# A change to a kernel

A Trainium2 kernel in raw Bass. Each change is traced through the code before it is run; then its result is given, and at the end why.

## The inputs

From the reference program:

~~~python
D_MODEL = 1024
BATCH = 1
SEQ = 256
DEPTH = 1
DEC_BATCH = 8
DEC_SEQ = 4
PAST_LEN = 1024
PAGE_SIZE = 128
MIX_W = D_MODEL
POOL_W = MIX_W // 2
POOL_WINDOWS = (2, 4, 8, 16)
N_POOL_GROUPS = 4
POOL_GW = POOL_W // N_POOL_GROUPS
POOL_STATE = 15
ATT_W = MIX_W - POOL_W
HEAD_DIM = 128
N_HEADS = ATT_W // HEAD_DIM
IDX_HEADS = 8
IDX_DIM = 64
TOPK_MAX = 256
ROPE_THETA = 10000.0
Q_BLOCK = 128
N_KEYS = 128
N_EXPERTS = N_KEYS * N_KEYS
PEER_HEADS = 8
PEER_TOPK = 16
PEER_QDIM = 256
PEER_HALF = PEER_QDIM // 2
PEER_BLOCK = 128
EPS = 1e-6
SPLIT_SIZES = (POOL_W, N_HEADS * HEAD_DIM, HEAD_DIM, HEAD_DIM, IDX_HEADS * IDX_DIM, IDX_DIM, IDX_HEADS)
IN_W = POOL_W + N_HEADS * HEAD_DIM + 2 * HEAD_DIM + IDX_HEADS * IDX_DIM + IDX_DIM + IDX_HEADS
kernel_name = "hybrid_pool_dsa_peer_step"
_drawn_inputs = setup_inputs
def setup_inputs(seed: int = 0) -> dict:
    key = jax.random.key(seed)
    ks = jax.random.split(key, 24)
    f32 = jnp.float32
    n_pages = PAST_LEN // PAGE_SIZE
    n_used = DEC_BATCH * n_pages
    n_pool = (n_used * 5 + 3) // 4
    nrm = lambda k, shape, s: jax.random.normal(k, shape, f32) * s
    perm = jax.random.permutation(ks[0], n_pool)[:n_used]
    return {
        "x_prompt": nrm(ks[1], (BATCH, SEQ, D_MODEL), 1.0),
        "x_sample": nrm(ks[2], (DEC_BATCH, DEC_SEQ, D_MODEL), 1.0),
        "cache_k": nrm(ks[3], (DEPTH, n_pool, PAGE_SIZE, HEAD_DIM), 1.0),
        "cache_v": nrm(ks[4], (DEPTH, n_pool, PAGE_SIZE, HEAD_DIM), 1.0),
        "cache_ik": nrm(ks[5], (DEPTH, n_pool, PAGE_SIZE, IDX_DIM), 1.0),
        "state_pool": nrm(ks[6], (DEPTH, DEC_BATCH, POOL_STATE, POOL_W), 1.0),
        "page_table": perm.reshape(DEC_BATCH, n_pages).astype(jnp.int32),
        "norm1_g": 1.0 + nrm(ks[7], (DEPTH, D_MODEL), 0.02),
        "w_in": nrm(ks[8], (DEPTH, D_MODEL, IN_W), D_MODEL ** -0.5),
        "q_norm_g": 1.0 + nrm(ks[9], (DEPTH, HEAD_DIM), 0.02),
        "k_norm_g": 1.0 + nrm(ks[10], (DEPTH, HEAD_DIM), 0.02),
        "w_pool": nrm(ks[11], (DEPTH, N_POOL_GROUPS, POOL_GW, POOL_GW), POOL_GW ** -0.5),
        "pool_scale": 1.0 + nrm(ks[12], (DEPTH, POOL_W), 0.1),
        "w_o": nrm(ks[13], (DEPTH, MIX_W, D_MODEL), MIX_W ** -0.5),
        "norm2_g": 1.0 + nrm(ks[14], (DEPTH, D_MODEL), 0.02),
        "w_pq": nrm(ks[15], (DEPTH, D_MODEL, PEER_HEADS * PEER_QDIM), D_MODEL ** -0.5),
        "sub_keys": nrm(ks[16], (DEPTH, PEER_HEADS, 2, N_KEYS, PEER_HALF), PEER_HALF ** -0.5),
        "expert_u": nrm(ks[17], (DEPTH, N_EXPERTS, D_MODEL), D_MODEL ** -0.5),
        "expert_v": nrm(ks[18], (DEPTH, N_EXPERTS, D_MODEL), 0.35),
    }
def setup_inputs(seed=0):
    import zlib
    import numpy as np
    out = dict(_drawn_inputs(seed))
    spreads = {}
    factors = {'q_norm_g': 5.968, 'norm2_g': 2.8}
    for name, (base, spread) in spreads.items():
        noise = np.random.default_rng([zlib.crc32(name.encode()), seed]).standard_normal(out[name].shape)
        drawn = base * np.exp(spread * noise) if base else spread * noise
        out[name] = __import__('jax').numpy.asarray(drawn.astype(out[name].dtype))
    for name, factor in factors.items():
        out[name] = (out[name] * factor).astype(out[name].dtype)
    return out
~~~

## The kernel

This version passes the check below. Parts that the changes do not touch are left out, as marked.

~~~python
from contextlib import ExitStack
import numpy as np
import concourse.bass as bass
from concourse import mybir
ALU = mybir.AluOpType
ACT = mybir.ActivationFunctionType
AX = mybir.AxisListType.X
F32 = mybir.dt.float32
F32R = mybir.dt.float32r
BF16 = mybir.dt.bfloat16
I32 = mybir.dt.int32
U32 = mybir.dt.uint32
P = 128
BANK = 512
EPS = 1e-6
THETA = 10000.0
NEG = -1e30
TAKEN = -3e38
WINDOWS = (2, 4, 8, 16)
def shape_constants(SEQ, DB, DS, PAST, NH, HD, IH, ID, NST):
    NT = SEQ + DB * DS
    pos = np.concatenate([np.arange(SEQ), np.tile(PAST + np.arange(DS), DB)]).astype(np.float32)
    tabs = []
    for dim in (HD, ID):
        half = dim // 2
        inv = (np.float32(THETA) ** (-np.arange(half, dtype=np.float32) / np.float32(half))).astype(np.float32)
        ang = pos[:, None] * inv[None, :]
        tabs += [np.cos(ang), np.sin(ang)]
    rope = np.concatenate(tabs, axis=1).astype(np.float32)
    NW = len(WINDOWS)
    band = np.zeros((SEQ, NW, SEQ), np.float32)
    band_state = np.zeros((DB * NST, NW, DB * DS), np.float32)
    band_new = np.zeros((DB * DS, NW, DB * DS), np.float32)
    for g, w in enumerate(WINDOWS):
        for t in range(SEQ):
            lo = max(0, t + 1 - w)
            band[lo:t + 1, g, t] = 1.0 / min(t + 1, w)
            band[t, g, t] -= 1.0
        for b in range(DB):
            for s in range(DS):
                for r in range(NST + s + 1 - w, NST + s + 1):
                    if r < NST:
                        band_state[b * NST + r, g, b * DS + s] = 1.0 / w
                    else:
# ... lines 45 to 51 stand in the diff
        for j in range(4):
            for h in range(IH):
                for s in range(DS):
# ... lines 55 to 60 stand in the diff
class Named(dict):
    def __init__(self, nc, ctx):
# ... lines 63 to 66 left out
def hybrid_kernel(nc, x_t, cache_kt, cache_v, cache_ikt, state_pool, page_table, gain_cols, head_gains,
# ... lines 68 to 71 left out
    DB, NPG = page_table.shape
    SEQ = k_prompt.shape[2]
    DS = k_sample.shape[2]
    D = x_t.shape[0] * x_t.shape[1]
    HD, PAGE = cache_kt.shape[2:]
    ID = cache_ikt.shape[2]
    NPOOL = cache_kt.shape[1]
    PAST = NPG * PAGE
    NST, PW = state_pool.shape[2:]
    NG = w_pool.shape[1]
    NH = (D - PW) // HD
    NK = keys_t.shape[2]
    RH = keys_t.shape[1] // 2
    IN_W = 4 * w_in_blocks.shape[3]
    ZQ = IN_W // 4
    IH = (IN_W - PW - NH * HD - 2 * HD - ID) // (ID + 1)
    TK = 16
    KC = D // P
    NS = DB * DS
    NT = SEQ + NS
    TILES = ((0, P), (P, P), (SEQ, NS))
    KEYS = PAST + DS
    KSEL_P = min(256, SEQ // 4)
    KSEL_S = min(256, KEYS // 4)
    SC = float(HD) ** -0.5
    RSLOTS = 2 * RH
# ... lines 98 to 106 left out
    psum = ctx.enter_context(nc.psum_tensor("psum", [P, 8, BANK], F32))
# ... lines 108 to 110 left out
    def at(name, off, shape, dt=F32):
        n = int(np.prod(shape[1:])) * (2 if dt == BF16 else 4)
        assert off * 4 + n <= WORDS * 4, (name, off, n, WORDS)
        high[0] = max(high[0], off * 4 + n)
        return nc.alloc_sbuf_tensor_at(name, shape, dt, offset=base + off * 4)
    cur = [0]
    def take(name, shape, dt=F32):
        n = (int(np.prod(shape[1:])) * (2 if dt == BF16 else 4) + 31) // 32 * 8
        t = at(name, cur[0], shape, dt)
        cur[0] += n
        return t
# ... lines 122 to 124 left out
    NU = NK
# ... lines 126 to 128 left out
    small = take("small", [P, 64])
# ... lines 130 to 144 left out
    cur[0] = W0
# ... lines 146 to 162 left out
    cur[0] = W0 + DB * NPG * HD
# ... lines 164 to 176 left out
    assert cur[0] <= Z0
    cur[0] = Z0
    z = take("z", [P, 3, IN_W])
    keysT = take("keysT", [P, RSLOTS, NK])
    A1 = cur[0]
    iqT = at("iqT", A1, [P, IH // 2, SEQ])
    ikT_p = at("ikT_p", A1 + IH // 2 * SEQ, [P, SEQ])
    sq2 = at("sq2", A1, [P, KC, NT])
# ... lines 185 to 188 left out
    assert cur[0] <= F0 + NK * NT
    cur[0] = F0 + NK * NT
    hT = at("hT", cur[0], [P, KC, NT])
# ... lines 192 to 209 stand in the diff
    rstd_b = take("rstd_b", [P, NT])
    ik_new = take("ik_new", [64, NS])
    w_fold = take("w_fold", [P, 2, NS])
    pnew = take("pnew", [P, 2, NS])
    assert cur[0] <= F0 + NK * NT + 10 * D
    cur[0] = F0 + NK * NT + 10 * D
# ... lines 216 to 221 left out
    assert cur[0] <= F0 + NK * NT + 10 * D + 2 * KC * NT
    cur[0] = F0 + NK * NT + 10 * D + 2 * KC * NT
# ... lines 224 to 230 stand in the diff
    cur[0] = T0
    cand = take("cand", [P, 2, 2, TK, TK])
    slots = take("slots", [P, 3, 3, RH, TK])
    picked = take("picked", [P, RH * TK, TK])
    assert cur[0] <= W0 + DB * NPG * HD
    hit = take("hit", [P, RH * TK, TK], BF16)
    cur[0] = Z0 + 2 * RSLOTS * NK
    sv = take("sv", [P, 3, RSLOTS, TK])
    fv = take("fv", [P, 3, RH, TK])
    q_rows = take("q_rows", [P, 2, P])
    assert cur[0] <= Z0 + 3 * IN_W
    cur[0] = D0
    si = take("si", [P, 3, RSLOTS, TK], U32)
    fi = take("fi", [P, 3, RH, TK], U32)
    q_tr = at("q_tr", F0 + 28 * SEQ, [P, 4, P])
    assert cur[0] <= F0 + NK * NT
    cur[0] = F0
# ... lines 248 to 269 left out
    cur[0] = H0
# ... lines 271 to 283 left out
    S = Named(nc, ctx)
# ... lines 285 to 357 left out
    def rs_copy(act, copy, q4):
        act.wait_ge(S["rs_psum"], 4 * q4 + 4)
        for t in range(2):
            a = copy(sr[:, t, 4 * q4:4 * q4 + 4, :].rearrange("p a b -> p (a b)"), psum[:, 4 + t, :])
        a.then_inc(S["rs_copied"], 1)
    with nc.Block() as block:
# ... lines 364 to 485 left out
        def _(pe):
# ... lines 487 to 512 left out
            for k in range(KC):
                pe.wait_ge(S["hT_ready"], k + 1)
                pe.wait_ge(S[f"w_in_in{k}"], 32)
                for j in range(4):
                    mm = pe.matmul(psum[32 * j:32 * j + 32, 0, 0:ZQ], hT[:, k, SEQ:NT],
                                   w_cols(j, k), start=(k == 0), stop=(k == KC - 1),
                                   tile_position=(0, 32 * j), skip_group_check=True)
# ... lines 520 to 527 left out
            def scores_s(g, q, keys, new, banks):
                for lo, w, bank in ((0, BANK, banks[0]), (BANK, BANK, banks[1]), (PAST, DS, banks[2])):
                    for j in range(4):
                        k = new(4 * g + j) if lo == PAST else keys(4 * g + j)[:, lo:lo + w]
                        mm = pe.matmul(psum[32 * j:32 * j + 32, bank, 0:w],
                                       q[:, 4 * g + j].rearrange("p h s -> p (h s)"), k, start=True, stop=True,
                                       skip_group_check=True, tile_position=(0, 32 * j))
                return mm
            z_prompt(2)
            pe.wait_ge(S["rstd_half"], 1)
# ... lines 538 to 557 left out
            for g in range(2):
                if g:
                    pe.wait_ge(S["idx_s_relu"], 1)
                scores_s(g, iq_s, lambda b: ikT[:, b, :], lambda b: ik_new[:, b * DS:(b + 1) * DS],
                         (0, 1, 2)).then_inc(S["idx_g_done"], 1)
                if g == 0:
# ... lines 564 to 573 stand in the diff
                n = P
                pe.wait_ge(S["rope_done"], t + 2)
# ... lines 576 to 584 left out
            pe.wait_ge(S["score_s_copied"], 1)
            prompt_heads(0)
            z_prompt(6)
            def prompt_idx(t):
# ... lines 589 to 591 left out
                for h in range(IH // 2):
                    for half in range(2):
                        rows = slice(ID * half, ID * (half + 1))
# ... lines 595 to 707 left out
            def rq(r, first=0, last=KC):
                if first == 0:
                    slice_in(KC + r)
                    if r == 1:
                        pe.wait_ge(S["log_s_copied"], 1)
                    if r >= 2:
                        pe.wait_ge(S["rq_copied"], r - 1)
                for k in range(first, last):
                    if r == 0:
                        pe.wait_ge(S["h2_ready"], k + 1)
                    mm = pe.matmul(psum[:, r % 2, 0:SEQ], w_slice[:, (KC + r) % SLICES, k, :], h2[:, k, 0:SEQ],
                                   start=(k == 0), stop=(k == KC - 1))
                if last == KC:
                    mm.then_inc(S["rq_psum"], 1)
            def rs(r):
                pe.wait_ge(S["rq_copied"], r + 1)
                if r == 0:
                    pe.wait_ge(S["keys_in"], 16)
                    pe.wait_ge(S["log_s_copied"], 2)
                q4 = r // 4
                if r % 4 == 0 and r >= 4:
                    pe.wait_ge(S["rs_copied"], q4)
                for t in range(2):
                    mm = pe.matmul(psum[:, 4 + t, (r % 4) * NK:(r % 4 + 1) * NK], q_ring[:, r % 2, t * P:(t + 1) * P],
                                   keysT[:, r, :], start=True, stop=True)
# ... lines 733 to 742 stand in the diff
                if g:
                    pe.wait_ge(S["sT_copied"], 1)
                for n in range(NPG):
                    tr(psum[:, 2 + n // 4, (n % 4) * P:(n % 4 + 1) * P], log_s[:, g, n * P:(n + 1) * P])
                tr(psum[0:NS, 6 + g, P:2 * P], pnew[:, g, :]).then_inc(S["sT_psum"], 1)
            def sample_values(g):
                pe.wait_ge(S["v_in"], 16 * DB * NPG)
                pe.wait_ge(S["sT_copied"], g + 1)
                for n in range(-1, NPG):
                    for j in range(4):
                        rows = slice(32 * j, 32 * j + 32)
                        a, b = ((pnewT[:, g, rows], z[0:NS, 2, O_V:O_V + HD]) if n < 0 else
                                ((probT_s, probT)[g][:, n, rows], v_cache[:, 4 * g + j, n, :]))
                        mm = pe.matmul(psum[rows, 6 + g, 0:HD], a, b, start=(n < 0), stop=(n == NPG - 1),
                                       tile_position=(0, 32 * j), skip_group_check=True)
                mm.then_inc(S["ys_psum"], 1)
            def sample_heads():
                for g in range(2):
                    pe.wait_ge(S["ys_rows_copied"], g + 1)
                    tr(psum[:, 2 + g, 0:P], ys_rows[:, g, :]).then_inc(S["ysT_psum"], 1)
            def sample_wo():
                pe.wait_ge(S["w_o_in"], 16 * KC)
                pe.wait_ge(S["ys_copied"], 2)
                for k in range(KC):
                    for j in range(4):
                        mm = pe.matmul(psum[32 * j:32 * j + 32, 6, 0:2 * P], catT[:, k, SEQ:NT],
                                       w_o_sb[:, 4 * (k // 4) + j, :, k % 4, :], start=(k == 0), stop=(k == KC - 1),
                                       tile_position=(0, 32 * j), skip_group_check=True)
                mm.then_inc(S["wo_s_psum"], 1)
            def sample_wo_t():
                pe.wait_ge(S["wo_rows_copied"], 1)
                for a in range(2):
                    mm = tr(psum[:, 7, a * P:(a + 1) * P], wo_rows[:, a, :])
                mm.then_inc(S["wo_sT_psum"], 1)
            def sample_ssq():
                pe.wait_ge(S["sq_summed"], 2)
                pe.matmul(psum[:, 2, 0:NS], ones[:, :], rstd_b[:, SEQ:NT], start=True, stop=True
                          ).then_inc(S["ssq_done"], 1)
# ... lines 781 to 813 stand in the diff
                for j in range(4):
                    slice_in(KC + RSLOTS + 4 * i + j)
                if i:
                    pe.wait_ge(S["rq_s_copied"], i)
                for k in range(KC):
                    for j in range(4):
                        mm = pe.matmul(psum[32 * j:32 * j + 32, 6, 0:P], h2[:, k, SEQ:NT], w_slice[:, j, k, :],
                                       start=(k == 0), stop=(k == KC - 1), tile_position=(0, 32 * j),
                                       skip_group_check=True)
# ... lines 823 to 828 left out
            def rs_s():
                pe.wait_ge(S["q_tr_copied"], 4)
                for j in range(4):
                    for i in range(4):
                        mm = pe.matmul(psum[32 * i:32 * i + 32, 0, j * NK:(j + 1) * NK],
                                       q_tr[:, i, 32 * j:32 * j + 32], keysT[:, 4 * i + j, :], start=True, stop=True,
                                       skip_group_check=True, tile_position=(0, 32 * i))
# ... lines 836 to 954 left out
        def _(act):
            def copy(out, in_):
                return act.activation(out, in_, ACT.Copy)
# ... lines 958 to 960 left out
            act.wait_ge(S["rstd_half"], 1)
            act.activation(rstd_a[:, 0:12], rstd_b[:, 0:12], ACT.Sqrt).then_inc(S["rstd_root"], 1)
            act.wait_ge(S["gains_in"], 16 * len(gain_loads))
            ik_loads(act, W_IK[0] + W_IK[1], W_IK[2])
            def head_root(i, n):
                act.wait_ge(S["head_var"], i + 1)
                act.activation(small[0:n, 16:16 + NH + 1], small[0:n, 8:8 + NH + 1], ACT.Sqrt
                               ).then_inc(S["head_root"], 1)
            def copy_z(i):
                t, j = UNITS[i]
                act.wait_ge(S["rstd_root"], 1)
                act.wait_ge(S["zp_done"], i + 1)
                act.activation(z[:, t, ZQ * j:ZQ * (j + 1)], psum[:, 4 + (i + 1) % 4, 0:ZQ], ACT.Copy,
# ... lines 974 to 981 stand in the diff
                copy(iqT[:, :, cols], psum[:, 2, :].rearrange("p (h t) -> p h t", h=IH // 2))
# ... lines 983 to 1001 left out
            copy(w_fold[:].rearrange("p a b -> p (a b)"), psum[:, 2, 0:2 * NS]).then_inc(S["w_fold_copied"], 1)
            head_root(1, P)
            relu_s(0)
# ... lines 1005 to 1012 stand in the diff
            copy_z(6)
            def idx_relu(t):
                act.wait_ge(S["idx_psum"], t + 1)
                out = (rel_p0, rel_p1)[t][:].rearrange("p h k -> p (h k)")
                rows = (psum[:, 5:7, :], psum[:, 0:4, :])[t].rearrange("p a b -> p (a b)")
                act.activation(out, rows, ACT.Relu).then_inc(S["idx_relu"], 1)
# ... lines 1019 to 1025 left out
            def prompt_exp(t):
# ... lines 1027 to 1030 left out
                for h in range(NH):
                    src = psum[:, 2, h * K:(h + 1) * K] if t == 0 else psum[:, h // 2, (h % 2) * K:(h % 2 + 1) * K]
                    a = act.activation(prob_p[:, h, 0:K], src,
                                       ACT.Exp, bias=small[:, 28 + 24 * t + h:29 + 24 * t + h], scale=SC,
                                       accum_out=small[:, 32 + 24 * t + h:33 + 24 * t + h])
                a.then_inc(S["p_exp"], 1)
            def copy_pT(t):
# ... lines 1038 to 1040 left out
                lo = 1 - t
                copy(probT[:, NH * lo:2 * NH, :].rearrange("p a b -> p (a b)"),
                     psum[:, 2 + lo:4, :].rearrange("p a b -> p (a b)")).then_inc(S["pT_copied"], 1)
# ... lines 1044 to 1057 left out
            for i, c in enumerate(CHUNKS):
                act.wait_ge(S["x1_prompt"], i + 1)
                act.activation(sq2[:, c, 0:SEQ], xT[:, c, 0:SEQ], ACT.Square).then_inc(S["sq2_ready"], 1)
            act.wait_ge(S["rstd_half"], 2)
# ... lines 1062 to 1067 stand in the diff
            def split_w(s, q, n, free=True):
                act.wait_ge(w_in_ring[s], 16 * q)
# ... lines 1070 to 1072 left out
            def copy_q(r):
                act.wait_ge(S["rq_psum"], r + 1)
                if r >= 2:
                    act.wait_ge(S["rs_psum"], r - 1)
                copy(q_ring[:, r % 2, :], psum[:, r % 2, 0:SEQ]).then_inc(S["rq_copied"], 1)
            def sample_exp(g):
                act.wait_ge(S["s_max"], g + 1)
                act.activation(log_s[:, g, :], log_s[:, g, :], ACT.Exp, bias=small[:, 42 + g:43 + g], scale=SC,
                               accum_out=small[:, 44 + g:45 + g]).then_inc(S["s_exp"], 1)
# ... lines 1082 to 1088 left out
            copy_q(0)
            copy_q(1)
# ... lines 1091 to 1116 stand in the diff
                copy(catT[:, NG:NG + NH, c0:c0 + 4 * DS].rearrange("p h (j s) -> p h j s", j=4),
                     psum[:, 2 + g, 0:P].rearrange("p (j h s) -> p h j s", j=4, s=DS)[:, 0:NH]
                     ).then_inc(S["ys_copied"], 1)
            act.wait_ge(S["wo_s_psum"], 1)
# ... lines 1121 to 1130 stand in the diff
            split_w(2, 1, 2, False)
            def split_v(v):
# ... lines 1133 to 1143 left out
            def hot_i(k):
                act.wait_ge(S["i_high_ready"], k + 1)
                for b in range(NB):
                    t = NB * k + b
                    a = act.activation(i_pair[:, k % 2, b, 1, :], i_pair[:, k % 2, b, 0, :].bitcast(F32), ACT.Copy,
                                       scale=w_ratio[:, t:t + 1])
                a.then_inc(S["i_low_ready"], 1)
            def weighing(k):
                n, s = G_AT + k, k % RING
                done = weighed(k)
# ... lines 1154 to 1203 left out
            act.activation(small[:, 63:64], gains[:, 0:1], ACT.Gelu)
# ... lines 1205 to 1207 left out
            for t in range(2):
                act.wait_ge(S["slots_psum"], t + 1)
# ... lines 1210 to 1219 stand in the diff
                for s in range(RING):
# ... lines 1221 to 1229 left out
            for s in range(RING):
                gated(NU // RING - 1, s, ends=True)
# ... lines 1232 to 1241 left out
            for i, (t, h) in enumerate(Y_ORDER):
                if h == 1:
                    act.wait_ge(S["y_psum"], i + 1)
                    copy(y_out[:, t, BANK * h:BANK * (h + 1)], y_bank(i)).then_inc(S["y_copied"], 1)
        @block.gpsimd
        def _(pool):
            steps = [0]
            def settle(ins):
                steps[0] += 1
                ins.then_inc(S["pool_step"], 1)
                pool.wait_ge(S["pool_step"], steps[0])
            pool.memset(ones[:, :], 1.0).then_inc(S["ones_set"], 1)
# ... lines 1254 to 1260 left out
            for i, t in enumerate(ORDER):
# ... lines 1262 to 1272 left out
                pool.tensor_tensor(tmp[0], x[:, :, 0], cos, ALU.mult)
                pool.tensor_tensor(tmp[1], x[:, :, 1], sin, ALU.mult)
                pool.tensor_tensor(tmp[2], x[:, :, 1], cos, ALU.mult)
                settle(pool.tensor_tensor(tmp[3], x[:, :, 0], sin, ALU.mult))
                pool.tensor_tensor(x[:, :, 0], tmp[0], tmp[1], ALU.subtract)
                pool.tensor_tensor(x[:, :, 1], tmp[2], tmp[3], ALU.add)
                pool.tensor_scalar(iw[0:n, t, :], z[0:n, t, O_IW:IN_W], float(IH) ** -0.5, None, ALU.mult
                                   ).then_inc(S["idx_rope_done"], 1)
                if i == 0:
# ... lines 1282 to 1288 stand in the diff
                page_loads(pool, first, cache_kt, kT[:].rearrange("p b k -> p (b k)"), PAGE, S["k_in_pool"], n)
            pool.wait_ge(S["zp_done"], 6)
            pool.wait_ge(S["idx_rope_done"], 3)
            pool.wait_ge(S["ident_in"], 16)
            pool.tensor_tensor(diag0[:], bc(ident[:], 1, IH), bc(iw[:, 0, :], 2, P), ALU.mult
                               ).then_inc(S["diag_ready"], 1)
            pool.tensor_tensor(diag1[:], bc(ident[:], 1, IH), bc(iw[:, 1, :], 2, P), ALU.mult
# ... lines 1296 to 1307 left out
            pool.tensor_tensor(h_split[:, :, 1, :], h2[:, :, 0:SEQ], h_split[:, :, 0, :].bitcast(F32),
                               ALU.subtract).then_inc(S["h_lo_p"], 1)
# ... lines 1310 to 1344 left out
        def _(dve):
            steps = [0]
            def settle(ins):
                steps[0] += 1
                ins.then_inc(S["dve_step"], 1)
                dve.wait_ge(S["dve_step"], steps[0])
# ... lines 1351 to 1365 left out
            dve.tensor_tensor(sq[:, 0, :], sq[:, 0, :], sq[:, 4, :], ALU.add).then_inc(S["sq_summed"], 1)
            dve.wait_ge(S["ssq_done"], 1)
            inverse_mean(rstd_b[:, 0:12], psum[:, 4, 0:12], D, S["rstd_half"])
            def rope_qk(i):
# ... lines 1370 to 1391 left out
                dve.tensor_tensor(x[:, :, 1], tmp[2], tmp[3], ALU.add).then_inc(S["rope_done"], 1)
            def take_top(score, work, rounds):
                best = top8[0:score.shape[0], :]
                for r in rounds:
                    left = score if r == 0 else work
                    settle(dve.max(best, left))
                    settle(dve.match_replace(work, best, left, TAKEN))
            dve.wait_ge(S["rstd_root"], 1)
            dve.wait_ge(S["z_s_done"], 1)
            for j in range(4):
                rows = slice(32 * j, 32 * j + 32)
                ins = dve.tensor_scalar(z[0:NS, 2, ZQ * j:ZQ * (j + 1)], psum[rows, 0, 0:ZQ], rstd_a[rows, 8:9], None,
                                        ALU.mult)
            ins.then_inc(S["z_s_copied"], 1)
            rope_qk(0)
            rope_qk(1)
            def max_p(t):
                dve.wait_ge(S["log_p_psum"], t + 1)
                rows = (psum[:, 2, :].rearrange("p (h k) -> p h k", h=NH) if t == 0 else
                        psum[:, 0:2, :].rearrange("p a (h k) -> p (a h) k", h=2))
                settle(dve.tensor_reduce(small[:, 24 + 24 * t:28 + 24 * t], rows, AX, ALU.max))
                dve.tensor_scalar(small[:, 28 + 24 * t:32 + 24 * t], small[:, 24 + 24 * t:28 + 24 * t], -SC, None, ALU.mult).then_inc(S["p_max"], 1)
            def select_p(t):
                K = SPAN[t]
                score, work = score_p[:, 0:K], work_p[:, 0:K]
                dve.wait_ge(S["idx_summed"], t + 1)
                dve.wait_ge(S["late_in"], 16 * len(late_loads))
                dve.tensor_tensor(score, psum[:, 7 - 7 * t, 0:K], causal[:, t, 0:K], ALU.add
                                  ).then_inc(S["score_p_ready"], 1)
                dve.wait_ge(S["score_p_ready"], t + 1)
                if t:
                    take_top(score, work, range(3))
                    max_p(0)
                    take_top(score, work, range(3, KSEL_P // 8))
                else:
                    take_top(score, work, range(KSEL_P // 8))
                settle(dve.tensor_tensor(work, work, score, ALU.is_equal))
                dve.scalar_tensor_tensor(bias_p[:, t, 0:K], work, NEG, causal[:, t, 0:K], ALU.mult, ALU.add
                                         ).then_inc(S["bias_p_ready"], 1)
            def norm_p(t):
                dve.wait_ge(S["p_exp"], t + 1)
                settle(dve.reciprocal(small[:, 36 + 24 * t:40 + 24 * t], small[:, 32 + 24 * t:36 + 24 * t]))
                K = SPAN[t]
                dve.tensor_tensor(prob_p[:, :, 0:K], prob_p[:, :, 0:K], bc(small[:, 36 + 24 * t:40 + 24 * t], 2, K), ALU.mult
                                  ).then_inc(S["p_norm"], 1)
            def add_wo(i):
                c = CHUNKS[i]
# ... lines 1439 to 1451 stand in the diff
            def h2_p(_):
                dve.wait_ge(S["rstd_root"], 2)
# ... lines 1454 to 1477 stand in the diff
            for g in range(2):
                dve.wait_ge(S["s_exp"], g + 1)
                settle(dve.reciprocal(small[:, 46 + g:47 + g], small[:, 44 + g:45 + g]))
                settle(dve.tensor_scalar(log_s[:, g, :], log_s[:, g, :], small[:, 46 + g:47 + g], None, ALU.mult))
                dve.tensor_tensor(pnew[:, g, :].rearrange("p (b s) -> p b s", b=DB), bc(own[:, g, :], 2, DS),
                                  bc(log_s[:, g, PAST:KEYS], 1, DB), ALU.mult).then_inc(S["pnew_ready"], 1)
            dve.wait_ge(S["wo_sT_psum"], 1)
            x_s = xT[:, :, SEQ:NT].rearrange("p (b a g) t -> p a b g t", a=2, g=2)
            for a in range(2):
                ins = dve.tensor_tensor(x_s[:, a], x_s[:, a], psum[:, 7, a * P:(a + 1) * P].rearrange(
                    "p (g b t) -> p b g t", g=2, b=2), ALU.add)
            ins.then_inc(S["x1_ready"], 1)
            dve.wait_ge(S["sq2_ready"], KC + 1)
            dve.tensor_reduce(rstd_b[:, SEQ:NT], sq2[:, :, SEQ:NT].rearrange("p c t -> p t c"), AX, ALU.add
                              ).then_inc(S["sq_summed"], 1)
            dve.wait_ge(S["ssq_done"], 3)
            inverse_mean(rstd_b[:, SEQ:NT], psum[:, 2, 0:NS], D, S["rstd_half"])
            dve.wait_ge(S["rstd_root"], 3)
# ... lines 1496 to 1498 left out
            def best16(tiles, values, places, left, sources):
                items = [(t, i) for t in tiles for i in range(len(sources[t]))]
                for t, i in items:
                    ins = dve.max(values[t][i][:, 0:8], sources[t][i])
                settle(ins)
                for t, i in items:
                    dve.max_index(places[t][i][:, 0:8], values[t][i][:, 0:8], sources[t][i])
                    ins = dve.match_replace(left[t][i], values[t][i][:, 0:8], sources[t][i], TAKEN)
                settle(ins)
                for t, i in items:
                    ins = dve.max(values[t][i][:, 8:16], left[t][i])
                settle(ins)
                for t, i in items:
                    ins = dve.max_index(places[t][i][:, 8:16], values[t][i][:, 8:16], left[t][i])
                settle(ins)
            def route(tiles, h0, blocks):
# ... lines 1515 to 1519 left out
                for t in tiles:
                    for i, h in enumerate(two):
                        ins = dve.tensor_tensor(cand[:, slot[t], i], bc(sv[:, t, 2 * h], 2, TK),
# ... lines 1523 to 1582 left out
            def hots(k):
# ... lines 1584 to 1589 left out
                ins.then_inc(S["i_high_ready"], 1)
# ... lines 1591 to 1597 left out
            def gate(s, n, steps, done=SEQ):
# ... lines 1599 to 1601 left out
                dve.tensor_tensor(row, psum[:, 2 + s, 0:done], row, ALU.mult).then_inc(S["act_free"], 1)
            def weigh(k):
# ... lines 1604 to 1612 left out
                dve.tensor_tensor(g[:, 0:n], g[:, 0:n], low[:, 0:n], ALU.add).then_inc(S["dve_step"], 1)
                dve.tensor_tensor(part[:, n:NU], g[:, n:NU], low[:, n:NU], ALU.add)
                dve.wait_ge(S["dve_step"], steps[0])
                dve.tensor_tensor(part[:, 0:n], g[:, 0:n], part[:, 0:n], ALU.mult).then_inc(S["g_done"], 1)
            def dot(u):
# ... lines 1618 to 1620 left out
                dve.scalar_tensor_tensor(rows_in[:, u % 2, :], rows_in[:, u % 2, :], 1.0, h_wide[:, :],
                                         ALU.mult, ALU.mult, accum_out=dots[:, u:u + 1]).then_inc(S["dots_done"], 1)
            def sum_row(u):
# ... lines 1624 to 1632 left out
                ins.then_inc(S["rows_summed"], 1)
            def low_w(n):
# ... lines 1635 to 1637 left out
                dve.tensor_tensor(lo, raw, w_hi[:, s].bitcast(F32), ALU.subtract).then_inc(S["w_lo_dve"], 1)
# ... lines 1639 to 1678 left out
            for i, (t, h) in enumerate(Y_ORDER):
                if h == 0:
                    dve.wait_ge(S["y_psum"], i + 1)
                    dve.tensor_copy(y_out[:, t, BANK * h:BANK * (h + 1)], y_bank(i)).then_inc(S["y_added"], 1)
    ctx.close()
_INS = ["cache_v", "state_pool", "page_table", "w_pool", "expert_u", "expert_v"]
def kernel(**inputs):
# ... lines 1686 to 1689 left out
    SEQ, D = inputs["x_prompt"].shape[1:]
    DB, DS, _ = inputs["x_sample"].shape
    _, _, PAGE, HD = inputs["cache_k"].shape
    ID = inputs["cache_ik"].shape[3]
    NST, PW = a["state_pool"].shape[2:]
    NH = (D - PW) // HD
    IH = (inputs["w_in"].shape[2] - PW - NH * HD - 2 * HD - ID) // (ID + 1)
    PAST = a["page_table"].shape[1] * PAGE
    KC = D // P
# ... lines 1699 to 1732 left out
~~~

## The check

Each version is built for the chip and then run in the instruction-level simulator with its race detector on. The run must end, and the outputs must be finite and agree with the reference within bounds. A version can fail by a data race, a semaphore race, a deadlock, NaN or inf, wrong values, a read of memory that it has not written, or a refusal by the build. The simulator fills memory that was never written with NaN and refuses most reads of bytes that still belong to an earlier tile.

## Change 1, to the kernel above

~~~diff
--- before.py
+++ after.py
@@ -45,7 +45,8 @@
                         band_new[b * DS + r - NST, g, b * DS + s] = 1.0 / w
                 band_new[b * DS + s, g, b * DS + s] -= 1.0
     causal = np.where(np.arange(SEQ)[None, :] <= np.arange(SEQ)[:, None], 0.0, NEG).astype(np.float32)
-    causal_new = np.where(np.arange(DS)[None, :] <= (np.arange(DB * DS) % DS)[:, None], 0.0, NEG).astype(np.float32)
+    causal_new = np.where(np.arange(DS)[:, None] <= (np.arange(DB * DS) % DS)[None, :], 0.0, NEG
+                          ).astype(np.float32).reshape(P, 1)
     fold = np.zeros((DB * DS, DB // 4, P), np.float32)
     own = np.zeros((P, DB // 4, DB), np.float32)
     for g in range(DB // 4):
@@ -55,6 +56,7 @@
                     row = 32 * j + h * DS + s
                     fold[(4 * g + j) * DS + s, g, row] = 1.0
                     own[row, g, 4 * g + j] = 1.0
+    fold = np.tile(fold, (P // (DB * DS), 1, 1))
     iota = np.tile(np.arange(P, dtype=np.float32)[None], (P, 1))
     return dict(c_rope=rope, c_band=band, c_band_state=band_state, c_band_new=band_new, c_causal=causal,
                 c_causal_new=causal_new, c_fold=fold, c_own=own, c_ident=np.eye(P, dtype=np.float32), c_iota=iota)
@@ -192,18 +194,29 @@
     catT = take("catT", [P, KC, NT])
     sq = at("sq", cur[0], [P, KC, NT])
     log_s = at("log_s", cur[0], [P, 2, KEYS])
-    rel_s = take("rel_s", [P, 2, KEYS])
-    bias_s = at("bias_s", cur[0], [NS, KEYS], BF16)
-    score_s = take("score_s", [NS, KEYS])
-    work_s = take("work_s", [NS, KEYS])
+    QK = PAST // 4
+    QW = QK + 1
+    SEL = cur[0]
+    rel_s = take("rel_s", [P, 2, 4, QW])
+    score4 = at("score4", SEL, [P, QW])
+    work4 = at("work4", SEL + 264, [P, QW])
+    sorted4 = at("sorted4", SEL + 528, [P, QK])
+    other2 = at("other2", SEL + 784, [2 * NS, QK])
+    pairs2 = [at(f"pairs2_{i}", SEL + 1040 + 256 * i, [2 * NS, QK]) for i in range(2)]
+    above4 = at("above4", SEL + 528, [P, QW])
+    equal4 = at("equal4", SEL + 792, [P, QW])
+    rank4 = at("rank4", SEL + 1056, [P, QK])
+    cur[0] += 2064
     qkT = take("qkT", [P, NH + 1, NT])
-    fold16 = take("fold16", [NS, 2, P], BF16)
+    fold16 = take("fold16", [P, 2, P], BF16)
+    bias4 = take("bias4", [P, QW], BF16)
+    mark4 = take("mark4", [P, 16])
     assert cur[0] <= F0 + NK * NT + 8 * D
     cur[0] = F0 + NK * NT + 8 * D
     q_s = take("q_s", [P, DB, 8, DS])
     iq_s = take("iq_s", [64, DB, IH, DS])
     q_ring = at("q_ring", cur[0], [P, 2, SEQ])
-    fold = take("fold", [NS, 2, P])
+    fold = take("fold", [P, 2, P])
     fold_iw = take("fold_iw", [NS, 2, P])
     pnewT = take("pnewT", [NS, 2, P])
     rstd_a = take("rstd_a", [P, NT])
@@ -224,7 +237,7 @@
     pages = take("pages", [1, DB * NPG], I32)
     iw = take("iw", [P, 3, IH])
     own = take("own", [P, 2, DB])
-    causal_new = take("causal_new", [NS, DS])
+    causal_new = take("causal_new", [P, 1])
     ones = take("ones", [P, P])
     sr = at("sr", Z0, [P, 2, RSLOTS, NK])
     T0 = F0 + 44 * SEQ
@@ -564,10 +577,10 @@
                     z_prompt(4, KC // 2)
             z_prompt(5, 0, 2)
             pe.wait_ge(S["idx_s_relu"], 2)
-            for lo, w, bank in ((0, BANK, 0), (BANK, BANK, 1), (PAST, DS, 2)):
-                for g in range(2):
-                    mm = pe.matmul(psum[0:NS, bank, 0:w], w_fold[:, g, :], rel_s[:, g, lo:lo + w],
-                                   start=(g == 0), stop=(g == 1))
+            for g in range(2):
+                for c in range(4):
+                    mm = pe.matmul(psum[32 * c:32 * c + 32, 0, 0:QW], w_fold[:, g, :], rel_s[:, g, c, :],
+                                   start=(g == 0), stop=(g == 1), skip_group_check=True, tile_position=(0, 32 * c))
             mm.then_inc(S["score_s_psum"], 1)
             z_prompt(5, 2)
             def prompt_heads(t):
@@ -733,10 +746,14 @@
                 mm.then_inc(S["rs_psum"], 1)
             def sample_spread(g):
                 pe.wait_ge(S["bias_s_ready"], 1)
+                pe.wait_ge(S["log_s_copied"], 2)
                 if g:
                     pe.wait_ge(S["s_max"], 1)
-                for lo, w, bank in ((0, BANK, 2), (BANK, BANK, 3), (PAST, DS, 6 + g)):
-                    mm = pe.matmul(psum[:, bank, 0:w], fold16[:, g, :], bias_s[:, lo:lo + w], start=True, stop=True)
+                for w0, w in ((0, QK), (QK, 1)):
+                    for c in range(4):
+                        rows = slice(32 * c, 32 * c + 32)
+                        mm = pe.matmul(psum[:, (2, 3, 6, 7)[c], w0:w0 + w], fold16[rows, g, :], bias4[rows, w0:w0 + w],
+                                       start=True, stop=True, skip_group_check=True, tile_position=(32 * c, 0))
                 mm.then_inc(S["spread_psum"], 1)
             def sample_probs(g):
                 pe.wait_ge(S["pnew_ready"], g + 1)
@@ -781,33 +798,40 @@
             sample_logits(0)
             sample_logits(1)
             rq(0)
-            for r in range(1, 11):
+            rq(1)
+            rs(0)
+            sample_spread(0)
+            rq(2)
+            rs(1)
+            sample_spread(1)
+            for r in range(3, 7):
                 rq(r)
                 rs(r - 1)
-            sample_spread(0)
+            sample_probs(0)
+            rq(7, 0, 4)
+            sample_probs(1)
+            rq(7, 4)
+            rs(6)
+            rq(8)
+            rs(7)
+            sample_values(0)
+            sample_values(1)
+            rq(9)
+            rs(8)
+            sample_heads()
+            rq(10, 0, 2)
+            sample_wo()
+            rq(10, 2, 4)
+            sample_wo_t()
+            rq(10, 4)
+            rs(9)
             rq(11)
             rs(10)
-            sample_spread(1)
-            rq(12)
-            rs(11)
-            sample_probs(0)
-            rq(13, 0, 4)
-            sample_probs(1)
-            sample_values(0)
-            sample_values(1)
-            rq(13, 4)
-            rs(12)
-            sample_heads()
-            rq(14, 0, 2)
-            sample_wo()
-            rq(14, 2, 4)
-            sample_wo_t()
-            rq(14, 4)
-            rs(13)
             sample_ssq()
-            rq(15)
-            rs(14)
-            rs(15)
+            for r in range(12, RSLOTS):
+                rq(r)
+                rs(r - 1)
+            rs(RSLOTS - 1)
             def rq_s(i):
                 if i == 0:
                     pe.wait_ge(S["h2_s_ready"], 1)
@@ -974,8 +998,9 @@
                                scale=rstd_a[:, 4 * t:4 * t + 1]).then_inc(S["zp_copied"], 1)
             def relu_s(g):
                 act.wait_ge(S["idx_g_done"], g + 1)
-                act.activation(rel_s[:, g, 0:PAST], psum[:, 0:2, :].rearrange("p a b -> p (a b)"), ACT.Relu)
-                act.activation(rel_s[:, g, PAST:KEYS], psum[:, 2, 0:DS], ACT.Relu).then_inc(S["idx_s_relu"], 1)
+                act.activation(rel_s[:, g, :, 0:QK], psum[:, 0:2, :].rearrange("p a (b k) -> p (a b) k", k=QK), ACT.Relu)
+                act.activation(rel_s[:, g, :, QK:QW], psum[:, 2, 0:DS].unsqueeze(2), ACT.Relu
+                               ).then_inc(S["idx_s_relu"], 1)
             def copy_heads(t):
                 act.wait_ge(S["heads_psum"], t + 1)
                 cols = slice(t * P, (t + 1) * P)
@@ -1005,8 +1030,7 @@
             copy_z(4)
             relu_s(1)
             act.wait_ge(S["score_s_psum"], 1)
-            copy(score_s[:, 0:PAST], psum[0:NS, 0:2, :].rearrange("p a b -> p (a b)"))
-            copy(score_s[:, PAST:KEYS], psum[0:NS, 2, 0:DS]).then_inc(S["score_s_copied"], 1)
+            copy(score4[:, :], psum[:, 0, 0:QW]).then_inc(S["score_s_copied"], 1)
             copy_z(5)
             copy_heads(0)
             head_root(2, P)
@@ -1062,6 +1086,7 @@
             act.activation(rstd_a[:, 0:SEQ], rstd_b[:, 0:SEQ], ACT.Sqrt).then_inc(S["rstd_root"], 1)
             def copy_log(g):
                 act.wait_ge(S["log_g_done"], g + 1)
+                act.wait_ge(S["bias_s_ready"], 1)
                 big, few = ((2, 1), (6, 5))[g]
                 copy(log_s[:, g, 0:PAST], psum[:, big:big + 2, :].rearrange("p a b -> p (a b)"))
                 copy(log_s[:, g, PAST:KEYS], psum[:, few, 0:DS]).then_inc(S["log_s_copied"], 1)
@@ -1091,26 +1116,23 @@
             act.wait_ge(S["h2_ready"], KC)
             copy(h_split[:, :, 0, :], h2[:, :, 0:SEQ]).then_inc(S["h_hi_p"], 1)
             copy_q(2)
+            sample_exp(0)
             copy_q(3)
+            sample_exp(1)
             copy_q(4)
             act.wait_ge(S["rows_out"], 16 * (9 + 1 + DB))
             rs_copy(act, copy, 0)
-            for r in range(5, 9):
+            for r in range(5, 7):
                 copy_q(r)
-            rs_copy(act, copy, 1)
-            for r in range(9, 11):
-                copy_q(r)
-            sample_exp(0)
-            copy_q(11)
-            sample_exp(1)
-            copy_q(12)
-            rs_copy(act, copy, 2)
             copy_sT(0)
             copy_sT(1)
+            copy_q(7)
+            copy_q(8)
+            rs_copy(act, copy, 1)
             for g in range(2):
                 act.wait_ge(S["ys_psum"], g + 1)
                 copy(ys_rows[:, g, :], psum[:, 6 + g, 0:HD]).then_inc(S["ys_rows_copied"], 1)
-            copy_q(13)
+            copy_q(9)
             for g in range(2):
                 act.wait_ge(S["ysT_psum"], g + 1)
                 c0 = SEQ + g * 4 * DS
@@ -1121,10 +1143,15 @@
             copy(wo_rows[:].rearrange("p a b -> p (a b)"), psum[:, 6, 0:2 * P]).then_inc(S["wo_rows_copied"], 1)
             act.wait_ge(S["x1_ready"], 1)
             act.activation(sq2[:, :, SEQ:NT], xT[:, :, SEQ:NT], ACT.Square).then_inc(S["sq2_ready"], 1)
+            copy_q(10)
+            copy_q(11)
+            act.wait_ge(S["rstd_half"], 3)
+            act.activation(rstd_a[:, SEQ:NT], rstd_b[:, SEQ:NT], ACT.Sqrt).then_inc(S["rstd_root"], 1)
+            copy_q(12)
+            rs_copy(act, copy, 2)
+            copy_q(13)
             copy_q(14)
             split_w(0, 1, 0, False)
-            act.wait_ge(S["rstd_half"], 3)
-            act.activation(rstd_a[:, SEQ:NT], rstd_b[:, SEQ:NT], ACT.Sqrt).then_inc(S["rstd_root"], 1)
             copy_q(15)
             split_w(1, 1, 1, False)
             rs_copy(act, copy, 3)
@@ -1210,10 +1237,10 @@
                 for i, dst in enumerate((iT, jT, wT)):
                     a = copy(dst[:, t * P:(t + 1) * P], psum[:, SLOT_BANKS[t], i * P:(i + 1) * P])
                 a.then_inc(S["slots_copied"], 1)
-            hot_i(0)
             with act.Fori(SLOTS_AT // RING, G_AT // RING) as m:
                 for s in range(RING):
                     ahead(m, s)
+            hot_i(0)
             for k in range(G_STEPS):
                 weighing(k)
             with act.Fori(G_END // RING, NU // RING - 1) as m:
@@ -1282,7 +1309,7 @@
                     pool.wait_ge(S["idx_rope_done"], 1)
                     for g in range(2):
                         pool.tensor_tensor(fold_iw[:, g, :].rearrange("t (j h s) -> t j h s", j=4, s=DS),
-                                           fold[:, g, :].rearrange("t (j h s) -> t j h s", j=4, s=DS),
+                                           fold[0:NS, g, :].rearrange("t (j h s) -> t j h s", j=4, s=DS),
                                            iw[0:NS, 2, :].unsqueeze(1).unsqueeze(3).to_broadcast([NS, 4, IH, DS]),
                                            ALU.mult).then_inc(S["fold_iw_ready"], 1)
             def k_loads(first, n):
@@ -1439,13 +1466,13 @@
                 dve.wait_ge(S["wo_psum"], i + 1)
                 dve.tensor_tensor(xT[:, c, 0:SEQ], xT[:, c, 0:SEQ], psum[:, 4 + c // 2, (c % 2) * SEQ:(c % 2 + 1) * SEQ],
                                   ALU.add).then_inc(S["x1_prompt"], 1)
-            dve.tensor_copy(fold16[:], fold[:])
+            dve.tensor_scalar(fold16[:], fold[:], -NEG, None, ALU.mult)
             dve.tensor_copy(iota16[:, :], iota[:, :]).then_inc(S["iota16_ready"], 1)
             dve.wait_ge(S["ident_in"], 16)
             dve.tensor_reduce(fold4[:, :], ident[:].rearrange("p (j t) -> p t j", t=NS), AX, ALU.add
                               ).then_inc(S["fold4_ready"], 1)
             dve.wait_ge(S["score_s_copied"], 1)
-            settle(dve.tensor_tensor(score_s[:, PAST:KEYS], score_s[:, PAST:KEYS], causal_new[:, :], ALU.add))
+            settle(dve.tensor_tensor(score4[:, QK:QW], score4[:, QK:QW], causal_new[:, :], ALU.add))
             def norm2_p(_):
                 dve.wait_ge(S["ssq_done"], 2)
                 inverse_mean(rstd_b[:, 0:SEQ], psum[:, 0, 0:SEQ], D, S["rstd_half"])
@@ -1454,24 +1481,107 @@
                 for c in range(KC):
                     dve.scalar_tensor_tensor(h2[:, c, 0:SEQ], xT[:, c, 0:SEQ], gains[:, KC + c:KC + c + 1],
                                              rstd_a[:, 0:SEQ], ALU.mult, ALU.mult).then_inc(S["h2_ready"], 1)
-            between = {1: ((rope_qk, 2),),
-                       4: ((select_p, 0),), 5: ((select_p, 1),), 6: ((norm_p, 0),),
-                       7: ((max_p, 1),), 8: ((norm_p, 1),), 17: ((norm2_p, 0), (h2_p, 0))}
-            between.update({13 + i: ((add_wo, 2 * i), (add_wo, 2 * i + 1)) for i in range(KC // 2)})
-            for r in range(KSEL_S // 8):
-                for step, which in between.get(r, ()):
-                    step(which)
-                take_top(score_s[:, :], work_s[:, :], [r])
-            settle(dve.tensor_tensor(work_s[:, :], work_s[:, :], score_s[:, :], ALU.is_equal))
-            dve.tensor_scalar(bias_s[:, 0:PAST], work_s[:, 0:PAST], NEG, None, ALU.mult)
-            dve.scalar_tensor_tensor(bias_s[:, PAST:KEYS], work_s[:, PAST:KEYS], NEG, causal_new[:, :], ALU.mult,
-                                     ALU.add).then_inc(S["bias_s_ready"], 1)
+            ROUNDS = KSEL_S // 8
+            quads = [slice(NS * c, NS * c + NS) for c in range(4)]
+            first2 = sorted4[0:2 * NS, :]
+            limit4, counts4, room4 = mark4[:, 0:1], mark4[:, 1:4], mark4[:, 4:6]
+            flat = small[0:NS, 32:56]
+            most, spare = flat[:, 0:1], flat[:, 1:2]
+            tallies = small[0:NS, 40:52].rearrange("p (k c) -> p k c", c=4)
+            room = small[0:NS, 52:60].rearrange("p (k c) -> p k c", c=4)
+            every = ones[:, 0:1].to_broadcast([P, QK])
+            def rounds(n):
+                for _ in range(n):
+                    r = done[0]
+                    left = score4[:, :] if r == 0 else work4[:, :]
+                    best = sorted4[:, 8 * r:8 * r + 8]
+                    settle(dve.max(best, left))
+                    if r < ROUNDS - 1:
+                        settle(dve.match_replace(work4[:, :], best, left, TAKEN))
+                    done[0] += 1
+            def join(_):
+                dve.tensor_copy(other2[quads[0], :], sorted4[quads[1], :])
+                settle(dve.tensor_copy(other2[quads[1], :], sorted4[quads[3], :]))
+                settle(dve.tensor_copy(sorted4[quads[1], :], sorted4[quads[2], :]))
+                settle(dve.tensor_tensor(pairs2[0][:, :], first2, other2[:, ::-1], ALU.max))
+            def order(stage):
+                a, b = (pairs2[(stage + i) % 2][:, :].rearrange("p (n h d) -> p n h d", h=2, d=QK >> (stage + 1))
+                        for i in range(2))
+                dve.tensor_tensor(b[:, :, 0], a[:, :, 0], a[:, :, 1], ALU.max)
+                settle(dve.tensor_tensor(b[:, :, 1], a[:, :, 0], a[:, :, 1], ALU.min))
+            def cut(_):
+                ends = pairs2[STAGES % 2]
+                settle(dve.tensor_copy(other2[quads[0], :], ends[quads[1], :]))
+                settle(dve.tensor_tensor(first2[quads[0], :], ends[quads[0], :], other2[quads[0], ::-1], ALU.max))
+                settle(dve.tensor_reduce(most, first2[quads[0], :], AX, ALU.min))
+                for q in quads:
+                    ins = dve.tensor_copy(limit4[q, :], most)
+                settle(ins)
+            def tally(_):
+                dve.scalar_tensor_tensor(above4[:, 0:QK], score4[:, 0:QK], limit4, every, ALU.is_gt, ALU.mult,
+                                         accum_out=counts4[:, 0:1])
+                dve.scalar_tensor_tensor(equal4[:, 0:QK], score4[:, 0:QK], limit4, every, ALU.is_equal, ALU.mult,
+                                         accum_out=counts4[:, 1:2])
+                dve.tensor_scalar(above4[:, QK:QW], score4[:, QK:QW], limit4, None, ALU.is_gt)
+                settle(dve.tensor_scalar(counts4[:, 2:3], score4[:, QK:QW], limit4, None, ALU.is_equal))
+                settle(dve.tensor_tensor(counts4[:, 0:1], counts4[:, 0:1], above4[:, QK:QW], ALU.add))
+                for c, q in enumerate(quads):
+                    ins = dve.tensor_copy(tallies[:, :, c], counts4[q, :])
+                settle(ins)
+                dve.tensor_tensor_scan(rank4[:, :], equal4[:, 0:QK], equal4[:, 0:QK], 0.0, ALU.add, ALU.max)
+                settle(dve.tensor_reduce(spare, tallies[:, 0, :], AX, ALU.add))
+            def admit(_):
+                ties = tallies[:, 1:3, :].rearrange("p k c -> p (k c)")
+                held = room.rearrange("p k c -> p (k c)")
+                settle(dve.tensor_scalar(spare, spare, -1.0, float(KSEL_S), ALU.mult, ALU.add))
+                settle(dve.tensor_tensor_scan(held, ties, ties, 0.0, ALU.add, ALU.max))
+                settle(dve.scalar_tensor_tensor(held, ties, spare, held, ALU.add, ALU.subtract))
+                for c, q in enumerate(quads):
+                    ins = dve.tensor_copy(room4[q, :], room[:, :, c])
+                settle(ins)
+                dve.scalar_tensor_tensor(equal4[:, 0:QK], rank4[:, :], room4[:, 0:1], equal4[:, 0:QK], ALU.is_le, ALU.mult)
+                settle(dve.scalar_tensor_tensor(equal4[:, QK:QW], room4[:, 1:2], 1.0, counts4[:, 2:3], ALU.is_ge, ALU.mult))
+                dve.scalar_tensor_tensor(bias4[:, :], above4[:, :], 1.0, equal4[:, :], ALU.subtract, ALU.add
+                                         ).then_inc(S["bias_s_ready"], 1)
+            done = [0]
+            STAGES = 8
+            assert QK == 1 << STAGES and ROUNDS * 8 == KSEL_S == QK
+            rounds(6)
+            rope_qk(2)
+            rounds(5)
+            select_p(0)
+            rounds(3)
+            select_p(1)
+            norm_p(0)
+            rounds(2)
+            max_p(1)
+            rounds(2)
+            norm_p(1)
+            rounds(ROUNDS - done[0])
+            add_wo(0)
+            join(0)
+            for i in range(1, 5):
+                add_wo(i)
+                order(2 * i - 2)
+                order(2 * i - 1)
+            add_wo(5)
+            cut(0)
+            add_wo(6)
+            tally(0)
+            add_wo(7)
+            admit(0)
+            norm2_p(0)
+            h2_p(0)
             for g in range(2):
                 dve.wait_ge(S["spread_psum"], g + 1)
-                dve.tensor_tensor(log_s[:, g, 0:PAST], log_s[:, g, 0:PAST],
-                                  psum[:, 2:4, :].rearrange("p a b -> p (a b)"), ALU.add)
-                settle(dve.tensor_tensor(log_s[:, g, PAST:KEYS], log_s[:, g, PAST:KEYS], psum[:, 6 + g, 0:DS],
-                                         ALU.add))
+                past = log_s[:, g, 0:PAST].rearrange("p (a k) -> p a k", k=QK)
+                new = log_s[:, g, PAST:KEYS].rearrange("p (a k) -> p a k", k=1)
+                for i, bank in enumerate((2, 6)):
+                    dve.tensor_tensor(past[:, 2 * i:2 * i + 2], past[:, 2 * i:2 * i + 2],
+                                      psum[:, bank:bank + 2, 0:QK], ALU.add)
+                    ins = dve.tensor_tensor(new[:, 2 * i:2 * i + 2], new[:, 2 * i:2 * i + 2],
+                                            psum[:, bank:bank + 2, QK:QW], ALU.add)
+                settle(ins)
                 settle(dve.tensor_reduce(small[:, 40 + g:41 + g], log_s[:, g, :], AX, ALU.max))
                 dve.tensor_scalar(small[:, 42 + g:43 + g], small[:, 40 + g:41 + g], -SC, None, ALU.mult
                                   ).then_inc(S["s_max"], 1)
~~~

### Trace

1. Hunks in order.
 - `causal_new` becomes [128,1] and `fold` is tiled to 128 rows.
 - SBUF: `rel_s` becomes [P,2,4,QW]. `score4`, `work4`, `sorted4`, `other2`, `pairs2`, `above4`, `equal4`, `rank4` sit on its bytes. `bias4` and `mark4` are new; `fold16`, `fold` and `causal_new` span P partitions.
 - PE: scores go to bank 0 in four column tiles; `sample_spread` goes to banks 2, 3, 6, 7 in four row tiles; the `rq`/`rs`/sample steps are reordered.
 - ACT: `relu_s`, the score copy, a `bias_s_ready` wait in `copy_log`, a new order of copies, and `hot_i(0)` after a loop.
 - Pool: `fold[0:NS]`.
 - DVE: a new selection over four quarters, and the bias add over new banks.

2. Space. QK=256, QW=257. `rel_s` takes 2056 words as before. `cur[0] += 2064` equals the two old takes of 1032. From `catT`: 2304+2056+2064+1440 (`qkT`)+128 (`fold16`)+136 (`bias4`)+16 (`mark4`)=8144 words, against the assert's 8192: 32576 of 32768 bytes. `fold` stays 256 words and `causal_new` stays 8 after padding. This fits.

3. Overlaps inside SEL. score4 0..257, work4 264..521, sorted4 528..784, other2 784..1040, pairs 1040..1296 and 1296..1552. Later above4 528..785, equal4 792..1049, rank4 1056..1312. `tally` first writes above4 after `cut` has settled its reduce over `first2`, and the pairs are dead by then. No live overlap.

4. Does `score4` overwrite `rel_s` while PE reads it? ACT waits `score_s_psum` 1, attached to the last of the eight matmuls, and the Trainium skill's TensorE page gives matmuls completing in program order. DVE writes `work4` only after `score_s_copied`. Closed.

5. Scores. ReLU reads banks 0 and 1 as four 256-wide blocks; `psum[:, 2, 0:DS].unsqueeze(2)` is [P,4,1], matching column 256 of each quarter. The matmul for (g,c) writes `psum[32c:32c+32, 0, 0:257]`, starting at g=0. Does c=1's start clear c=0's sum? The Trainium skill's PSUM page puts the zero region at bank × quadrant, and each c has its own quadrant. 257 columns fit a bank. All 128 partitions are written before the copy.

6. Causal column. `arange(DS)[:,None] <= s` flattened gives row 32c+t for key c, token t, the same as score4's rows. A masked key becomes about -1e30, far below any cutoff with 1024 past keys.

7. Selection. KSEL_S=min(256,257)=256 and ROUNDS=32; the assert holds. Rounds are 6+5+3+2+2=18, then 14. Round 0 reads score4; the last writes sorted4[248:256]. `join`: other2 gets quarters 1 and 3, settles, then sorted4's second quadrant takes quarter 2. The max with the reversed partner gives the top 256 of each pair as a bitonic row. `order` runs stages 0..7, d=128..1; stage 7 writes pairs2[0], and `cut` reads pairs2[8%2=0]. The second merge needs only its minimum: the 256th value. Correct.

8. Does an unsettled first instruction of a pair leave stale data? In `order` the first op writes b's half 0 and only the second is waited on. The Trainium skill says the VectorE queue is strict FIFO and wants a wait for a same-engine read after write; the wait on the later instruction covers the earlier one. The scan is followed by a settled reduce before rank4 is read. The pointer scalars `limit4`, `spare` and `room4` are each settled before use.

9. Ties. `tallies` is [32,3,4]: above, equal past, equal new. The scan over 8 counts is inclusive; ties+spare-held is the room before each quarter, spare being 256 minus the total above. Past quarters precede new keys, matching index order. `rank <= room` and `room >= 1` admit exactly the spare. bias4=above-1+equal is 0 or -1, exact in bf16; fold16 is 1e30 where fold is 1, so the product is 0 or -1e30.

10. `small` columns. `most` is 32, `spare` 33, tallies 40..51, room 52..59. Prompt sums use 32..35 and 56..59, negated maxima 28..31 and 52..55. All are read by `norm_p(1)`, which waits `p_exp` 2, before `cut`. Sample columns 40..47 are written later. Closed.

11. Quadrants and operands. Two-input instructions all start at partition 0: `first2`, `other2[...]`, `ends[quads[0]]`. Cross-quadrant moves are one-input copies. `other2[:, ::-1]` is a -1 step; the Trainium skill lists -1 among unit steps.

12. `sample_spread`. Row tile c reads partitions 32c of `fold16` and `bias4` and writes only bank (2,3,6,7)[c], so no two row tiles share a bank. The second pass writes column 256; start clears bits, not data. Bank users: `((2, 1), (6, 5))[g]` puts g=0 logits in 2, 3, 1 and g=1 in 6, 7, 5. Bank 7 with g=0 is read by the second copy, but PE waits `log_s_copied` 2 first. g=1 waits `s_max` 1, after DVE's reads. `sample_probs(0)` waits `pnew_ready` 1, which follows both spread reads. Closed.

13. `log_s` covers score4 and the rest: `copy_log` waits `bias_s_ready`, incremented by the last reader. The increment precedes `norm2_p`, on which ACT's earlier wait `rstd_half` 2 depends, so no cycle. `q_ring` overlaps `fold`, but the first `copy_q` follows h2, after the fold16 write.

14. The PE and ACT ladder.
 - Start: rq0, rq1, rs0, spread0, rq2, rs1, spread1. ACT copies q0..q2, meets `s_max` 1, q3, `s_max` 2, q4, then rs_copy 0 at rs_psum 4. rs4 needs rs_copied 1. Fine.
 - Middle: rs5 needs rq_copied 6. probs0 needs DVE only; copy_sT(0) follows q6, whose rq6 is already issued. probs1 gets sT_copied 1. rs7 needs q7; q8 needs rs_psum 7; rs_copy 1 needs 8; rs8 needs rs_copied 2, before the ys copies. Fine.
 - Late: q9 precedes the ysT copies, and rq9 precedes `sample_heads`. `sample_wo_t` needs wo_rows_copied; ACT then waits `x1_ready`, DVE waits `wo_sT_psum`. rs10 needs q10, after that. ssq needs `sq_summed` 2 from DVE; ACT waits `rstd_half` 3 after q11, which needs rq_psum 12 (rq11) and rs_psum 10 (rs9).
 - End: rs12 needs rs_copied 3; rs_copy 2 needs rs_psum 12 (rs11). q15 needs rs14 or earlier. No cycle.

15. Early `sr` writes: rs_copy 1 reaches at most Z0+3072, while sample V sits in z's third row from Z0+3728. `fv` overlaps V, but `route` comes after DVE's `wo_sT_psum` wait.

16. Unseen: the V and `w_o` loads' own waits, the scratch of `rope_qk`, the load calls for `fold` and `causal_new`, and `ahead`/PE around `hot_i(0)`. Nothing printed ties `hot_i(0)` to the `ahead` loop.

17. DVE's bias add: `past[:, 0:2]` with banks 2:4, `past[:, 2:4]` with banks 6:8, `new` likewise with column 256; shapes [P,2,256] and [P,2,1], one PSUM input each. Log data is ordered through spread's `log_s_copied` wait.

18. Weighing. No fault follows from the printed lines. The riskiest new access is spread's write of banks 6 and 7 for g=0, closed by `pe.wait_ge(S["log_s_copied"], 2)`; next is `log_s` over the selection buffers, closed by the `bias_s_ready` wait. The remaining risk lies in unseen scratch placement and load gating. A pass is forecast.

Verdict before the run: it passes the check (chance of passing: 79 in 100).

### Result

The version passed the check. It also gave the right result on a Trainium2 chip.

## Why change 1 passed

A near version failed with a data race:

~~~text
PsumBankConflict: PSUM bank conflict (core 0): PE WRITE(psum) and the earlier PE WRITE(psum) both use PSUM bank 2, partitions 0-31, and nothing orders them: the earlier instruction is PE instruction #379 and engine PE is only synchronized with PE instructions through #368. PSUM collision: two Tensor Engine matmuls from different row tiles (stationary operands at SBUF partitions 0 and 32, tiling mode 32x128) write the same PSUM bank quadrant (partitions 0-127 and 0-127) without ordering. The PE array runs different row tiles of one tiling mode concurrently; on trn2 this is NRT error 1004 (PSUM_COLLISION) at 4 or more fp32 columns per matmul and silently wrong sums at 1-2 columns.
[cut]
~~~

From that version to this one:

~~~diff
--- before.py
+++ after.py
@@ -753,7 +753,6 @@
                     for c in range(4):
                         rows = slice(32 * c, 32 * c + 32)
-                        out = psum[:, 2 + c // 2, (c % 2) * QK:(c % 2 + 1) * QK] if w > 1 else psum[:, 6 + g, c:c + 1]
-                        mm = pe.matmul(out, fold16[rows, g, :], bias4[rows, w0:w0 + w], start=True, stop=True,
-                                       skip_group_check=True, tile_position=(32 * c, 0))
+                        mm = pe.matmul(psum[:, (2, 3, 6, 7)[c], w0:w0 + w], fold16[rows, g, :], bias4[rows, w0:w0 + w],
+                                       start=True, stop=True, skip_group_check=True, tile_position=(32 * c, 0))
                 mm.then_inc(S["spread_psum"], 1)
             def sample_probs(g):
@@ -1576,8 +1575,12 @@
             for g in range(2):
                 dve.wait_ge(S["spread_psum"], g + 1)
-                dve.tensor_tensor(log_s[:, g, 0:PAST], log_s[:, g, 0:PAST],
-                                  psum[:, 2:4, :].rearrange("p a b -> p (a b)"), ALU.add)
-                settle(dve.tensor_tensor(log_s[:, g, PAST:KEYS], log_s[:, g, PAST:KEYS], psum[:, 6 + g, 0:DS],
-                                         ALU.add))
+                past = log_s[:, g, 0:PAST].rearrange("p (a k) -> p a k", k=QK)
+                new = log_s[:, g, PAST:KEYS].rearrange("p (a k) -> p a k", k=1)
+                for i, bank in enumerate((2, 6)):
+                    dve.tensor_tensor(past[:, 2 * i:2 * i + 2], past[:, 2 * i:2 * i + 2],
+                                      psum[:, bank:bank + 2, 0:QK], ALU.add)
+                    ins = dve.tensor_tensor(new[:, 2 * i:2 * i + 2], new[:, 2 * i:2 * i + 2],
+                                            psum[:, bank:bank + 2, QK:QW], ALU.add)
+                settle(ins)
                 settle(dve.tensor_reduce(small[:, 40 + g:41 + g], log_s[:, g, :], AX, ALU.max))
                 dve.tensor_scalar(small[:, 42 + g:43 + g], small[:, 40 + g:41 + g], -SC, None, ALU.mult
~~~

The easiest place to break was `sample_spread`. Its matmuls contract over `rows = slice(32 * c, 32 * c + 32)` with `tile_position=(32 * c, 0)`, so the four values of c are four row tiles, each writing all 128 output partitions.

The rule comes from the message and the Trainium skill's PSUM page: different row tiles may not write one bank × quadrant at the same time, and software must keep them apart.

The near version used `psum[:, 2 + c // 2, ...]`. There c=0 and c=1 both wrote bank 2 and c=2 and c=3 both wrote bank 3, on different columns. Its one-column pass put all four c in bank `6 + g`. The message names bank 2 and operands at partitions 0 and 32, so c=0 against c=1.

The passing line `psum[:, (2, 3, 6, 7)[c], w0:w0 + w]` gives each row tile its own bank in both passes. A bank's two writes therefore come from the same row tile.

The price is that g=0 now also writes bank 7, which `copy_log(1)` reads. `pe.wait_ge(S["log_s_copied"], 2)` orders that. Before g=1 rewrites the four banks, `s_max` 1 shows that DVE has finished reading them. The DVE adds follow the same layout: banks 2:4 and 6:8, columns 0:256 and 256:257.

The trace in hindsight. The forecast was right. Step 12 decided it: "no two row tiles share a bank" is exactly what the near version lacked. Step 18 ranked the bank 6 and 7 writes against the log copy as riskiest, and that is also a real hazard, closed by the wait it quotes.

Step 14 has one wrong value: "q15 needs rs14 or earlier". `copy_q(15)` waits for `rs_psum` 14, which `rs(13)` reaches; the absence of a cycle stands.

The recounts of 8144 words, 18 then 14 rounds, and the 3072 and 3728 offsets hold. Step 16 left `hot_i(0)`, the loads and the `rope_qk` scratch open because their lines are left out; the result settles them for the simulator's check, and the chip run gave the right result.

To carry over. When a matmul is split over the contraction rows into row tiles, list the PSUM bank that each tile writes in every pass. Disjoint columns of one bank do not separate row tiles, and any bank added to separate them needs its earlier readers waited for.
